# A change to a kernel

A Trainium2 kernel in Tile for eight cores. Each change is traced through the code before it is run; then its result is given, and at the end why.

## The inputs

From the reference program:

~~~python
D_MODEL = 1024
BATCH = 1
SEQ = 256
DEPTH = 4
CTX_LEN = 256
GRID_W = 64
N_MIXERS = 3
N_HEADS = 16
HEAD_DIM = D_MODEL // N_HEADS
ATTN_SCALE = HEAD_DIM ** -0.5
WIN_ROWS_MAX = 8
WIN_COLS = 16
RPB_ROWS = 2 * WIN_ROWS_MAX - 1
RPB_COLS = 2 * WIN_COLS - 1
CONF_KERNEL = 31
SHORT_KERNEL = 3
D_FF = 4 * D_MODEL
N_MOD = 6
EPS = 1e-6
N_NA = (DEPTH + 2) // 3
N_CONF = (DEPTH + 1) // 3
N_SC = DEPTH // 3
kernel_name = "hybrid_na_conformer_shortconv_dit"
_first_inputs = setup_float32
_narrow_inputs = setup_float32
~~~

The reference program's inputs, by name, type and shape, before any split over the cores:

~~~text
x: bfloat16 [1, 256, 1024]
c: bfloat16 [1, 1024]
ctx: bfloat16 [1, 256, 1024]
c_ctx: bfloat16 [1024]
mod_w: bfloat16 [4, 1024, 6144]
mod_b: bfloat16 [4, 6144]
norm1_g: bfloat16 [4, 1024]
norm2_g: bfloat16 [4, 1024]
mlp_w1: bfloat16 [4, 1024, 4096]
mlp_w2: bfloat16 [4, 4096, 1024]
na_wqkv: bfloat16 [2, 1024, 3072]
na_wo: bfloat16 [2, 1024, 1024]
na_rpb: bfloat16 [2, 16, 15, 31]
cv_w1: bfloat16 [1, 1024, 2048]
cv_b1: bfloat16 [1, 2048]
cv_dw: bfloat16 [1, 31, 1024]
cv_dwb: bfloat16 [1, 1024]
cv_ln_g: bfloat16 [1, 1024]
cv_ln_b: bfloat16 [1, 1024]
cv_w2: bfloat16 [1, 1024, 1024]
cv_b2: bfloat16 [1, 1024]
sc_win: bfloat16 [1, 1024, 3072]
sc_conv: bfloat16 [1, 3, 1024]
sc_wout: bfloat16 [1, 1024, 1024]
final_g: bfloat16 [1024]
~~~

## The kernel

This version passes the check below.

~~~python
import dataclasses
import ml_dtypes
import numpy as np
import concourse.bass as bass
from concourse import mybir
BF = mybir.dt.bfloat16
F32 = mybir.dt.float32
ALU = mybir.AluOpType
ACT = mybir.ActivationFunctionType
AX = mybir.AxisListType
T = 256
EPS = 1e-6
FILL = 0.6
NEG = -1e30
LAT, CTX = 0, 1
CORES = ("core_a", "core_b", "hbm")
def input_shard_spec():
    ax = CORES
    return {
        "x": (None, None, ax),
        "ctx": (None, None, ax),
        "mod_w": (None, None, ax),
        "mod_b": (None, ax),
        "norm1_g": (None, ax),
        "norm2_g": (None, ax),
        "mlp_w1": (None, None, ax),
        "mlp_w2": (None, ax, None),
        "na_wo": (None, None, ax),
        "na_rpb": (None, ax, None, None),
        "cv_dw": (None, None, ax),
        "cv_dwb": (None, ax),
        "cv_ln_g": (None, ax),
        "cv_ln_b": (None, ax),
        "cv_w2": (None, None, ax),
        "cv_b2": (None, ax),
        "sc_conv": (None, None, ax),
        "sc_wout": (None, None, ax),
        "final_g": (ax,),
    }
R_C, R_CC, R_MODB, R_N1, R_N2, N_EARLY = 0, 8, 16, 40, 44, 48
R_FG, R_DWB, R_LNG, R_LNB, R_B2, R_B1, R_DW, R_SC, N_ROWS = 48, 49, 50, 51, 52, 53, 55, 86, 89
def _consts():
    ident = np.eye(128, dtype=np.float32)
    flip = np.zeros((128, 128), np.float32)
    for h in range(2):
        for q in range(64):
            flip[h * 64 + 63 - q, h * 64 + q] = 8.0
    mask = np.zeros((128, 64), np.float32)
    for p in range(128):
        qc = 63 - p % 64
        lo = min(max(qc - 8, 0), 48)
        for kc in range(64):
            if not lo <= kc < lo + 16:
                mask[p, kc] = NEG
    return np.concatenate([ident, flip, mask], axis=1).astype(ml_dtypes.bfloat16)
class Wait:
    def __init__(self, us, hot=True):
        self.us, self.hot = us, hot
class Kern:
    def __init__(self, tc, ins, outs):
        self.tc, self.nc, self.ins, self.out = tc, tc.nc, ins, outs[0]
        self.uid = 0
    def mm(self, shape=(128, 512), dt=F32):
        return self.pmm.tile(list(shape), dt, tag="mm", name="mm")
    def sm(self, shape, dt=F32):
        return self.psm.tile(list(shape), dt, tag="sm", name="sm")
    def wk(self, shape, dt, tag, bufs=2):
        return self.work.tile(list(shape), dt, tag=tag, name=tag, bufs=bufs)
    def next_sem(self):
        s = self.cc.sems[self.uid]
        self.uid += 1
        return s
    def send(self, pairs):
        sem = self.next_sem()
        total = 0
        for dst, src, pat in pairs:
            kw = {"rearrange": pat[1]} if pat[0] == "a2a" else {"repeat": pat[1]}
            total += self.cc.remote_dma_broadcast_einops(dst[:], src, remote_sem=sem, **kw)
        return sem, total, [d[:] for d, _, _ in pairs]
    def arrive(self, sent):
        sem, total, dsts = sent
        self.cc.wait_inc(sem, total, acquire=dsts, expected_ns=2500)
    def paced(self, inst, depth):
        q = self.loads
        if depth and len(q) >= depth:
            self.tc.add_manual_dep(
                inst.ins, q[-depth].ins.name,
                mybir.DependencyInfo(mybir.DependencyClass.Sync, mybir.DependencyReason.DATA),
                reason="load pacing")
        q.append(inst)
    def load_weights(self):
        nc, ins, W = self.nc, self.ins, self.wpool
        pid = nc.sync.partition_id()
        own = bass.ds(pid * 128, 128)
        self.loads, depth = [], 0
        def ld(out, in_):
            self.paced(nc.sync.dma_start(out=out, in_=in_), depth)
        def mod(l):
            t = self.mpool.tile([128, 8, 768], BF, tag="modw", name="modw")
            for a in range(3):
                for b in range(2):
                    ld(
                        out=t[:, 4 * b:4 * b + 4, a * 256:(a + 1) * 256],
                        in_=ins["mod_w"][l, b * 512:(b + 1) * 512, a * 256:(a + 1) * 256].rearrange(
                            "(k p) c -> p k c", p=128))
            self.modw[l] = t
        def strided(src, nb, name):
            t = W.tile([128, 8, nb, 128], BF, name=name, tag="win", bufs=3)
            for k in range(8):
                ld(
                    out=t[:, k], in_=src[k * 128:(k + 1) * 128, :].rearrange("p (j c) -> p j c", j=nb)[:, :, own])
            return t
        def plain(src, kt, n, name, parts=2):
            t = W.tile([128, kt, n], BF, name=name, tag=name[:2], bufs=4 if n == 128 else 3)
            s = src.rearrange("(k p) c -> p k c", p=128)
            st = kt // parts
            for a in range(parts):
                ld(out=t[:, a * st:(a + 1) * st], in_=s[:, a * st:(a + 1) * st])
            return t
        def mlp(l):
            self.w1[l] = plain(ins["mlp_w1"][l], 8, 512, f"w1_{l}", 4)
            self.w2[l] = plain(ins["mlp_w2"][l], 4, 1024, f"w2_{l}", 4)
        self.modw, self.w1, self.w2, self.wqkv, self.wo = {}, {}, {}, {}, {}
        mod(0)
        depth = 4
        self.wqkv[0] = strided(ins["na_wqkv"][0], 3, "wqkv0")
        self.load_rpb(0)
        depth = 3
        self.wo[0] = plain(ins["na_wo"][0], 8, 128, "wo0")
        mlp(0)
        depth = 2
        mod(1)
        self.load_late()
        self.cvw1 = strided(ins["cv_w1"][0], 2, "cvw1")
        self.cvw2 = plain(ins["cv_w2"][0], 8, 128, "wo_cv")
        mlp(1)
        mod(2)
        self.load_rpb(1)
        self.scw = strided(ins["sc_win"][0], 3, "scw")
        self.scwo = plain(ins["sc_wout"][0], 8, 128, "wo_sc")
        mlp(2)
        mod(3)
        self.wqkv[1] = strided(ins["na_wqkv"][1], 3, "wqkv1")
        self.wo[1] = plain(ins["na_wo"][1], 8, 128, "wo1")
        mlp(3)
    def load_small(self):
        nc, ins, C = self.nc, self.ins, self.cpool
        cf = C.tile([128, 320], BF, name="constb")
        table = nc.inline_tensor(_consts(), "consts")
        rows = C.tile([N_EARLY, 128], BF, name="rows")
        xin = C.tile([128, 2, 2, 128], BF, name="xin")
        nc.sync.dma_start(out=rows[R_C:R_C + 8, :], in_=ins["c"][0].rearrange("(r c) -> r c", c=128))
        nc.sync.dma_start(out=rows[R_CC:R_CC + 8, :], in_=ins["c_ctx"][:].rearrange("(r c) -> r c", c=128))
        nc.sync.dma_start(out=cf[:], in_=table[:, :])
        nc.scalar.dma_start(out=rows[R_MODB:R_MODB + 24, :], in_=ins["mod_b"][:, :].rearrange("l (m c) -> (l m) c", c=128))
        nc.scalar.dma_start(out=rows[R_N1:R_N1 + 4, :], in_=ins["norm1_g"][:, :])
        nc.scalar.dma_start(out=rows[R_N2:R_N2 + 4, :], in_=ins["norm2_g"][:, :])
        nc.scalar.dma_start(out=xin[:, CTX], in_=ins["ctx"][0].rearrange("(t p) c -> p t c", p=128))
        nc.scalar.dma_start(out=xin[:, LAT], in_=ins["x"][0].rearrange("(t p) c -> p t c", p=128))
        self.cf, self.rows0, self.xin = cf, rows, xin
    def load_rpb(self, sl):
        nc, ins = self.nc, self.ins
        b = self.cpool.tile([128, 7, 64], BF, name=f"rpb{sl}")
        for h in range(2):
            base = ins["na_rpb"][sl, h]
            ap = dataclasses.replace(base, offset=base.offset + 4 * 31 + 15 - 63, ap=[[1, 64], [31, 7], [1, 64]])
            nc.sync.dma_start(out=b[h * 64:(h + 1) * 64], in_=ap)
        self.bias[sl] = b
    def load_late(self):
        nc, ins, C = self.nc, self.ins, self.cpool
        rows = C.tile([N_ROWS - N_EARLY, 128], BF, name="rows1")
        def put(r, n, src):
            nc.sync.dma_start(out=rows[r - N_EARLY:r - N_EARLY + n, :], in_=src)
        pid = nc.sync.partition_id()
        put(R_FG, 1, ins["final_g"][:].rearrange("(r c) -> r c", r=1))
        put(R_DWB, 1, ins["cv_dwb"][:, :])
        put(R_LNG, 1, ins["cv_ln_g"][:, :])
        put(R_LNB, 1, ins["cv_ln_b"][:, :])
        put(R_B2, 1, ins["cv_b2"][:, :])
        put(R_B1, 2, ins["cv_b1"][0].rearrange("(j c) -> j c", j=2)[:, bass.ds(pid * 128, 128)])
        put(R_DW, 31, ins["cv_dw"][0])
        put(R_SC, 3, ins["sc_conv"][0])
        self.rows1 = rows
    def prepare(self):
        nc, C = self.nc, self.cpool
        cf, rows, xin = self.cf, self.rows0, self.xin
        self.identb = cf[:, 0:128]
        self.flip = cf[:, 128:256]
        self.maskf = cf[:, 256:320]
        self.onesb = C.tile([128, 1], BF, name="onesb")
        nc.vector.memset(self.onesb[:], 1.0)
        self.onesf = C.tile([128, 1], F32, name="onesf")
        nc.vector.memset(self.onesf[:], 1.0)
        self.eps = C.tile([128, 1], F32, name="eps")
        nc.vector.memset(self.eps[:], EPS)
        self.avg8 = C.tile([8, 128], F32, name="avg8")
        nc.vector.memset(self.avg8[:], 1.0 / 1024.0)
        ps = self.sm([128, N_EARLY], BF)
        nc.tensor.transpose(ps[:], rows[:], self.identb[0:N_EARLY, 0:N_EARLY])
        self.pc = C.tile([128, N_ROWS], F32, name="pc")
        nc.vector.tensor_copy(self.pc[:, 0:N_EARLY], ps[:])
        craw = self.pc[:, R_C:R_C + 16]
        th = C.tile([128, 16], F32, name="cth")
        nc.vector.tensor_scalar(th[:], craw, -80.0, None, ALU.max)
        nc.scalar.activation(th[:], th[:], ACT.Exp, scale=-1.0)
        nc.vector.tensor_scalar(th[:], th[:], 1.0, None, ALU.add)
        nc.vector.reciprocal(th[:], th[:])
        nc.vector.tensor_tensor(th[:], craw, th[:], ALU.mult)
        self.cs = C.tile([128, 2, 16], BF, name="cs")
        nc.vector.tensor_copy(self.cs[:, 0], th[:])
        nc.vector.tensor_tensor(self.cs[:, 1], th[:], self.cs[:, 0], ALU.subtract)
        self.x = {}
        for s in (CTX, LAT):
            px = self.sm([128, 2, 128], BF)
            for t in range(2):
                nc.tensor.transpose(px[:, t], xin[:, s, t, :], self.identb)
            x = self.wk([128, T], F32, f"x{s}", 3)
            nc.vector.tensor_copy(x[:], px[:].rearrange("p t c -> p (t c)"))
            self.x[s] = x
    def mask(self, sl):
        b = self.bias[sl][:]
        self.nc.gpsimd.tensor_tensor(b, b, self.maskf[:, None, :].to_broadcast([128, 7, 64]), ALU.add)
    def late_consts(self):
        nc, C = self.nc, self.cpool
        n = N_ROWS - N_EARLY
        ps = self.sm([128, n], BF)
        nc.tensor.transpose(ps[:], self.rows1[:], self.identb[0:n, 0:n])
        nc.vector.tensor_copy(self.pc[:, N_EARLY:N_ROWS], ps[:])
        self.diag = C.tile([128, 31, 128], BF, name="diag")
        self.diag3 = C.tile([128, 3, 128], BF, name="diag3")
        yield 0.2
        for j in range(34):
            d, r = (self.diag[:, j], R_DW + j) if j < 31 else (self.diag3[:, j - 31], R_SC + j - 31)
            if j % 2:
                nc.scalar.activation(d, self.identb, ACT.Copy, scale=self.pc[:, r:r + 1])
                yield Wait(0.3, hot=False)
            else:
                nc.vector.tensor_scalar(d, self.identb, self.pc[:, r:r + 1], None, ALU.mult)
    def mod(self, l):
        nc, C = self.nc, self.cpool
        ps = self.sm([128, 6, 4])
        w = self.modw[l]
        cs = self.cs[:].rearrange("p e (s k) -> p (e s) k", s=2)
        for m in range(6):
            for k in range(8):
                nc.tensor.matmul(ps[:, m, :], w[:, k, m * 128:(m + 1) * 128], cs[:, :, k],
                                 start=k == 0, stop=k == 7)
        snd = C.tile([128, 6, 2], F32, name=f"modsnd{l}")
        for s in (LAT, CTX):
            nc.vector.tensor_tensor(snd[:, :, s], ps[:, :, s], self.pc[:, R_MODB + 6 * l:R_MODB + 6 * l + 6], ALU.add)
            nc.vector.tensor_tensor(snd[:, :, s], ps[:, :, 2 + s], snd[:, :, s], ALU.add)
        sent = self.send([(self.modall[l], snd[:].rearrange("p m s -> p (m s)"), ("ag", "R p f -> S p R f"))])
        yield Wait(3.0)
        self.arrive(sent)
        own = C.tile([128, 6, 2], F32, name=f"modown{l}")
        v = self.modall[l][:].rearrange("p r (m s) -> p (r m) s", s=2).rearrange("p (j b) s -> p b j s", b=8)
        nc.vector.tensor_copy(own[:], v[:, bass.ds(self.pid_v, 1)].rearrange("p b j s -> p (b j) s"))
        gs = C.tile([128, 2, 2], F32, name=f"gs{l}")
        for n, (row, j) in enumerate(((R_N1, 1), (R_N2, 4))):
            nc.vector.tensor_scalar(gs[:, n, :], own[:, j, :], 1.0, self.pc[:, row + l:row + l + 1], ALU.add, ALU.mult)
        self.gs[l], self.own[l] = gs, own
    def rsqrt(self, out, in_):
        nc = self.nc
        n = in_.shape[-1]
        lg = self.wk([128, T + 2], F32, "f", 10)
        nc.scalar.activation(lg[:, 0:n], in_, ACT.Ln, bias=self.eps[:])
        nc.scalar.activation(out, lg[:, 0:n], ACT.Exp, scale=-0.5)
    def send_norm(self, s, l, n, precise=False):
        nc = self.nc
        while l not in self.own:
            yield Wait(0.3)
        x = self.x[s]
        pl = self.wk([128, T + 2], BF, f"pl{s}")
        nc.vector.tensor_scalar(pl[:, 0:T], x[:], self.gs[l][:, n, s:s + 1], None, ALU.mult)
        sq = self.wk([128, T], BF, f"sq{s}")
        nc.scalar.activation(sq[:], x[:], ACT.Square)
        nc.vector.tensor_copy(pl[:, T:T + 2], self.own[l][:, 3 * n, s:s + 1].to_broadcast([128, 2]))
        b = self.turn[s] = 1 - self.turn[s]
        ev, ra = self.ev[s][b], self.rows[s]
        sent = self.send([(ev, pl[:], ("ag", "R p f -> S p R f"))])
        lo = None
        if precise:
            lo = self.wk([128, T], BF, f"lo{s}", 1)
            nc.vector.scalar_tensor_tensor(lo[:], x[:], self.gs[l][:, n, s:s + 1], pl[:, 0:T], ALU.mult, ALU.subtract)
        yield Wait(0.7)
        ps = self.sm([1, T])
        nc.tensor.matmul(ps[:], self.onesb[:], sq[:], start=True, stop=True)
        row = self.wk([1, T], F32, f"row{s}", 1)
        nc.scalar.copy(row[:], ps[:])
        sent_row = self.send([(ra, row[:], ("ag", "R p f -> S (R p) f"))])
        sent_lo = self.send([(self.rv[s], lo[:], ("ag", "R p f -> S p R f"))]) if precise else None
        yield Wait(2.6, hot=False)
        self.arrive(sent)
        self.got[s] = ev, sent_row, sent_lo
    def scale_row(self, s, sent_row):
        nc = self.nc
        self.arrive(sent_row)
        pr = self.sm([128, T])
        nc.tensor.matmul(pr[:], self.avg8[:], self.rows[s][:], start=True, stop=True)
        self.rsqrt(self.R[s][:, 0:T], pr[:])
    def mms(self, lhs, rhs, n, ps=None, stop=True, cols=T):
        start = ps is None
        if start:
            ps = self.mm()
        for k in range(n):
            self.nc.tensor.matmul(ps[:, 0:cols], lhs(k), rhs(k), start=start and k == 0, stop=stop and k == n - 1)
        return ps
    def proj(self, ev, lhs, stop=True):
        return self.mms(lhs, lambda k: ev[:, k, 0:T + 1], 8, None, stop, T + 1)
    def scaled(self, ps, s):
        t = self.wk([128, T + 2], F32, "f", 10)
        self.nc.vector.tensor_tensor(t[:, 0:T + 1], ps[:, 0:T + 1], self.R[s][:, 0:T + 1], ALU.mult)
        return t
    def out_proj(self, s, pay, lhs, gate):
        b = self.turn[s] = 1 - self.turn[s]
        ev = self.ev[s][b]
        sent = self.send([(ev, pay[:], ("ag", "R p f -> S p R f"))])
        yield Wait(2.8)
        self.arrive(sent)
        ps = self.mms(lhs, lambda k: ev[:, k, 0:T], 8)
        self.add_res(s, ps[:, 0:T], gate)
        yield 1.1
    def add_res(self, s, ps, gate):
        x = self.wk([128, T], F32, f"x{s}", 3)
        self.nc.vector.scalar_tensor_tensor(x[:], ps, gate, self.x[s][:], ALU.mult, ALU.add)
        self.x[s] = x
    def mlp(self, s, l):
        nc = self.nc
        yield from self.send_norm(s, l, 1)
        ev, sent_row, _ = self.got[s]
        w1, w2 = self.w1[l], self.w2[l]
        h = self.wk([128, 4, T], BF, f"h{s}", 1)
        def up(c):
            return self.proj(ev, lambda k: w1[:, k, c * 128:(c + 1) * 128])
        def relu2(c, ps):
            t = self.scaled(ps, s)
            nc.vector.tensor_scalar(t[:, 0:T], t[:, 0:T], t[:, T:T + 1], 0.0, ALU.add, ALU.max)
            nc.scalar.activation(h[:, c], t[:, 0:T], ACT.Square)
        prev = up(0)
        yield 1.1
        self.scale_row(s, sent_row)
        for c in range(1, 4):
            cur = up(c)
            relu2(c - 1, prev)
            prev = cur
            yield 1.1
        part = self.wk([128, 8, T], BF, f"big{s}", 1)
        def down(ps, d, ks):
            for k in ks:
                nc.tensor.matmul(ps, w2[:, k, d * 128:(d + 1) * 128], h[:, k], start=k == 0, stop=k == 3)
        for half in range(2):
            d = 4 * half
            pa, pb = self.mm([128, 2, T]), self.mm([128, 2, T])
            if half == 0:
                down(pa[:, 0], d, range(3))
                relu2(3, prev)
                down(pb[:, 0], d + 1, range(3))
                yield 0.8
                down(pa[:, 0], d, (3,))
                down(pb[:, 0], d + 1, (3,))
            else:
                down(pa[:, 0], d, range(4))
                down(pb[:, 0], d + 1, range(4))
            down(pa[:, 1], d + 2, range(4))
            nc.scalar.copy(part[:, d:d + 3:2], pa[:])
            down(pb[:, 1], d + 3, range(4))
            nc.vector.tensor_copy(part[:, d + 1:d + 4:2], pb[:])
            yield 2.2 if half else 1.4
        rv = self.rv[s]
        sent = self.send([(rv, part[:], ("a2a", "R p S f -> S p R f"))])
        yield Wait(3.2)
        self.arrive(sent)
        ps = self.mms(lambda k: self.identb, lambda k: rv[:, k], 8)
        self.add_res(s, ps[:, 0:T], self.own[l][:, 5, s:s + 1])
        yield 1.1
    def qkv(self, s, l, sl, want_q):
        nc = self.nc
        precise = l == 0
        yield from self.send_norm(s, l, 0, precise)
        ev, sent_row, sent_lo = self.got[s]
        w = self.wqkv[sl]
        loq = precise and s == LAT
        def block(j, stop):
            return self.proj(ev, lambda k: w[:, k, j, :], stop)
        def low(j, ps):
            self.mms(lambda k: w[:, k, j, :], lambda k: self.rv[s][:, k], 8, ps)
        def put_k(ps):
            t = self.scaled(ps, s)
            b = t[:, T:T + 1]
            if precise:
                nc.scalar.activation(self.kTf[:, s], t[:, 0:T], ACT.Identity, bias=b)
            if s == CTX or not precise:
                nc.vector.tensor_scalar(self.kT[:, s], t[:, 0:T], b, None, ALU.add)
        def put_q(ps):
            t = self.scaled(ps, s)
            q = self.qbdf if loq else self.qbd
            for h in range(2):
                p = slice(h * 64, h * 64 + 64)
                nc.scalar.activation(q[p, :, h, :], t[p, 0:T].rearrange("p (a c) -> p a c", a=4),
                                     ACT.Identity, bias=t[p, T:T + 1])
        pk = block(1, not precise)
        yield 1.1
        self.scale_row(s, sent_row)
        pv = block(2, True)
        yield 1.5
        if not precise:
            put_k(pk)
        t = self.scaled(pv, s)
        v = self.wk([128, T], BF, f"vT{s}", 1)
        nc.scalar.activation(v[:], t[:, 0:T], ACT.Identity, bias=t[:, T:T + 1])
        if want_q:
            pq = block(0, not loq)
            yield 1.1
            if not loq:
                put_q(pq)
        if precise:
            self.arrive(sent_lo)
            low(1, pk)
            put_k(pk)
            yield 1.1
        if loq:
            low(0, pq)
            put_q(pq)
            yield 1.1
        ps = self.sm([128, 2, 128], BF)
        for c in range(2):
            nc.tensor.transpose(ps[:, c], v[:, c * 128:(c + 1) * 128], self.identb)
        nc.vector.tensor_copy(self.V[:, s], ps[:])
        self.kv.add((s, l))
        yield 0.2
    def attend(self, s, sl):
        nc = self.nc
        while (CTX, 3 * sl) not in self.kv:
            yield Wait(0.3)
        nk = 4 if s == LAT else 2
        lo = 0 if s == LAT else T
        n = nk * 128
        PT = self.wk([128, 4, 2, T], BF, f"big{s}", 1)
        full = sl == 0 and s == LAT
        qb, kb = (self.qbdf, self.kTf) if full else (self.qbd, self.kT)
        st = {}
        def scores(qr):
            S = self.mm()
            q = qb[:, qr].rearrange("p h c -> p (h c)")
            keys = kb[:].rearrange("p s t -> p (s t)")[:, lo:lo + n]
            if s == LAT:
                nc.tensor.matmul(S[:, 0:T], self.flip,
                                 self.bias[sl][:, 3 - qr:7 - qr].rearrange("p a c -> p (a c)"), start=True, stop=False)
                nc.tensor.matmul(S[:, 0:T], q, keys[:, 0:T], start=False, stop=True)
                nc.tensor.matmul(S[:, T:n], q, keys[:, T:n], start=True, stop=True)
            else:
                nc.tensor.matmul(S[:, 0:n], q, keys, start=True, stop=True)
            mx = self.wk([128, 2], F32, f"mx{s}", 4)
            nc.vector.tensor_reduce(mx[:, 0:1], S[:, 0:n], AX.X, ALU.max)
            nc.vector.tensor_scalar(mx[:, 0:1], mx[:, 0:1], -0.125, None, ALU.mult)
            P = self.wk([128, 512], BF, "P", 5)
            nc.scalar.activation(P[:, 0:n], S[:, 0:n], ACT.Exp, bias=mx[:, 0:1], scale=0.125, accum_out=mx[:, 1:2])
            st[qr] = P, mx
        def norm(qr):
            P, mx = st[qr]
            nc.vector.reciprocal(mx[:, 1:2], mx[:, 1:2])
            nc.vector.tensor_scalar(P[:, 0:n], P[:, 0:n], mx[:, 1:2], None, ALU.mult)
        def flip(qr):
            P, _ = st[qr]
            pt = self.mm([128, 4, 2, 64], BF)
            for c in range(nk):
                nc.tensor.transpose(pt[:, c].rearrange("p h q -> p (h q)"), P[:, c * 128:(c + 1) * 128], self.identb)
            dst = PT[:, 0:nk, :, qr * 64:(qr + 1) * 64]
            if qr % 2:
                nc.scalar.copy(dst, pt[:, 0:nk])
            else:
                nc.vector.tensor_copy(dst, pt[:, 0:nk])
        cost = (1.3 if full else 0.5) if s == LAT else 0.2
        scores(0)
        yield cost
        scores(1)
        norm(0)
        yield cost
        scores(2)
        norm(1)
        yield cost
        flip(0)
        yield 0.3
        scores(3)
        norm(2)
        yield cost
        flip(1)
        norm(3)
        yield 0.5
        flip(2)
        yield 0.6
        flip(3)
        yield Wait(0.5, hot=False)
        pay = self.wk([128, T + 2], BF, f"pl{s}")
        nc.gpsimd.memset(pay[:, T:T + 2], 0.0)
        for h in range(2):
            p = slice(h * 64, h * 64 + 64)
            o = self.mm()
            for c in range(nk):
                ss, cc = (LAT, c) if s == LAT and c < 2 else (CTX, c % 2)
                nc.tensor.matmul(o[p, 0:T], self.V[:, ss, cc, h * 64:(h + 1) * 64], PT[:, c, h, :],
                                 start=c == 0, stop=c == nk - 1)
            if h:
                nc.scalar.copy(pay[p, 0:T], o[p, 0:T])
            else:
                nc.vector.tensor_copy(pay[p, 0:T], o[p, 0:T])
        self.pay[s] = pay
        yield 0.3 * nk
    def sigmoid(self, z):
        nc = self.nc
        t = self.wk([128, T], F32, "f", 10)
        nc.vector.scalar_tensor_tensor(t[:], z[:], -1.0, z[:], ALU.mult, ALU.min)
        nc.scalar.activation(t[:], t[:], ACT.Exp)
        nc.scalar.activation(t[:], t[:], ACT.Ln, bias=1.0)
        yield Wait(1.2)
        nc.vector.scalar_tensor_tensor(t[:], z[:], 0.0, t[:], ALU.min, ALU.subtract)
        nc.scalar.activation(t[:], t[:], ACT.Exp)
        return t
    def conformer(self, s, l):
        nc = self.nc
        yield from self.send_norm(s, l, 0)
        ev, sent_row, _ = self.got[s]
        while not self.taps:
            yield Wait(0.3)
        w = self.cvw1
        own = self.own[l]
        pg = self.proj(ev, lambda k: w[:, k, 1, :])
        yield 1.1
        self.scale_row(s, sent_row)
        pa = self.proj(ev, lambda k: w[:, k, 0, :])
        yield 1.5
        tg = self.scaled(pg, s)
        bb = self.wk([128, 2], F32, f"bb{s}", 1)
        nc.vector.tensor_scalar(bb[:, 1:2], tg[:, T:T + 1], self.pc[:, R_B1 + 1:R_B1 + 2], None, ALU.add)
        th = self.wk([128, T], F32, "f", 10)
        nc.vector.tensor_scalar(th[:], tg[:, 0:T], bb[:, 1:2], None, ALU.add)
        th = yield from self.sigmoid(th)
        ta = self.scaled(pa, s)
        nc.vector.tensor_scalar(bb[:, 0:1], ta[:, T:T + 1], self.pc[:, R_B1:R_B1 + 1], None, ALU.add)
        u = self.upad[s]
        nc.vector.scalar_tensor_tensor(u[:, 15:15 + T], ta[:, 0:T], bb[:, 0:1], th[:], ALU.add, ALU.mult)
        gb = self.wk([128, 1], F32, f"gb{s}", 1)
        nc.vector.tensor_scalar(gb[:, 0:1], own[:, 2, s:s + 1], self.pc[:, R_B2:R_B2 + 1], None, ALU.mult)
        x2 = self.wk([128, T], F32, f"x{s}", 3)
        nc.vector.tensor_scalar(x2[:], self.x[s][:], gb[:, 0:1], None, ALU.add)
        self.x[s] = x2
        yield Wait(2.2, hot=False)
        ps = self.mm()
        for j in range(31):
            nc.tensor.matmul(ps[:, 0:T], self.diag[:, j], u[:, j:j + T], start=j == 0, stop=j == 30)
            if j % 8 == 7:
                yield 1.1
        us = self.wk([128, 2, T], F32, f"us{s}", 1)
        dwb = self.pc[:, R_DWB:R_DWB + 1]
        nc.vector.tensor_scalar(us[:, 0], ps[:, 0:T], dwb, None, ALU.add)
        nc.scalar.activation(us[:, 1], ps[:, 0:T], ACT.Square, bias=dwb)
        yield Wait(0.6)
        pst = self.sm([1, 2, T])
        for e in range(2):
            nc.tensor.matmul(pst[:, e], self.onesf[:], us[:, e], start=True, stop=True)
        row = self.wk([1, 2, T], F32, f"row{s}", 1)
        nc.scalar.copy(row[:], pst[:])
        sa = self.srow[s]
        sent = self.send([(sa, row[:].rearrange("p a t -> p (a t)"), ("ag", "R p f -> S (R p) f"))])
        yield Wait(3.0)
        self.arrive(sent)
        pm = self.sm([128, 2, T])
        for e in range(2):
            nc.tensor.matmul(pm[:, e], self.avg8[:], sa[:, e * T:(e + 1) * T], start=True, stop=True)
        yield 1.0
        d = self.wk([128, T], F32, "f", 10)
        m2 = self.wk([128, T], F32, "f", 10)
        nc.scalar.activation(m2[:], pm[:, 0], ACT.Square)
        nc.vector.tensor_tensor(d[:], us[:, 0], pm[:, 0], ALU.subtract)
        var = self.wk([128, T], F32, "f", 10)
        nc.vector.tensor_tensor(var[:], pm[:, 1], m2[:], ALU.subtract)
        nc.vector.tensor_scalar(var[:], var[:], 0.0, None, ALU.max)
        self.rsqrt(var[:], var[:])
        yield Wait(1.0)
        nc.vector.tensor_tensor(d[:], d[:], var[:], ALU.mult)
        y = self.wk([128, T], F32, "f", 10)
        nc.vector.tensor_scalar(y[:], d[:], self.pc[:, R_LNG:R_LNG + 1], self.pc[:, R_LNB:R_LNB + 1], ALU.mult, ALU.add)
        th2 = yield from self.sigmoid(y)
        yield Wait(0.4)
        pay = self.wk([128, T + 2], BF, f"pl{s}")
        nc.gpsimd.memset(pay[:, T:T + 2], 0.0)
        nc.vector.tensor_tensor(pay[:, 0:T], y[:], th2[:], ALU.mult)
        self.pay[s] = pay
    def shortconv(self, s, l):
        nc = self.nc
        yield from self.send_norm(s, l, 0)
        ev, sent_row, _ = self.got[s]
        w = self.scw
        pv = self.proj(ev, lambda k: w[:, k, 2, :])
        yield 1.1
        self.scale_row(s, sent_row)
        pc = self.proj(ev, lambda k: w[:, k, 1, :])
        yield 1.5
        tv = self.scaled(pv, s)
        v = self.wk([128, T], F32, "f", 10)
        nc.scalar.activation(v[:], tv[:, 0:T], ACT.Identity, bias=tv[:, T:T + 1])
        tcg = self.scaled(pc, s)
        u = self.cpad[s]
        nc.vector.scalar_tensor_tensor(u[:, 1:1 + T], tcg[:, 0:T], tcg[:, T:T + 1], v[:], ALU.add, ALU.mult)
        pb = self.proj(ev, lambda k: w[:, k, 0, :])
        tb = self.scaled(pb, s)
        yield 1.1
        ps = self.mm()
        for j in range(3):
            nc.tensor.matmul(ps[:, 0:T], self.diag3[:, j], u[:, j:j + T], start=j == 0, stop=j == 2)
        pay = self.wk([128, T + 2], BF, f"pl{s}")
        nc.gpsimd.memset(pay[:, T:T + 2], 0.0)
        nc.vector.scalar_tensor_tensor(pay[:, 0:T], tb[:, 0:T], tb[:, T:T + 1], ps[:, 0:T], ALU.add, ALU.mult)
        self.pay[s] = pay
        yield 0.4
    def final(self):
        nc = self.nc
        x = self.x[LAT]
        sq = self.wk([128, T], BF, "sq0")
        nc.scalar.activation(sq[:], x[:], ACT.Square)
        xf = self.wk([128, T], BF, "pl0")
        nc.vector.tensor_scalar(xf[:], x[:], self.pc[:, R_FG:R_FG + 1], None, ALU.mult)
        pss = self.sm([128, 2])
        px = self.mm([128, 2, 128], BF)
        for t in range(2):
            nc.tensor.transpose(px[:, t], xf[:, t * 128:(t + 1) * 128], self.identb)
        for t in range(2):
            nc.tensor.matmul(pss[:, t:t + 1], sq[:, t * 128:(t + 1) * 128], self.onesb[:], start=True, stop=True)
        pf = self.wk([128, T], BF, "pf", 1)
        fs = self.wk([128, 2], F32, "fs", 1)
        nc.vector.tensor_copy(pf[:, 0:T], px[:].rearrange("p t c -> p (t c)"))
        nc.scalar.copy(fs[:], pss[:])
        sent = self.send([(self.evf, pf[:], ("ag", "R p f -> S p R f")), (self.fsa, fs[:], ("ag", "R p f -> S p R f"))])
        yield Wait(3.0)
        self.arrive(sent)
        ss = self.wk([128, 2], F32, "fss", 1)
        nc.vector.tensor_reduce(
            ss[:], self.fsa[:].rearrange("p r t -> p t r"), AX.X, ALU.add)
        nc.vector.tensor_scalar(ss[:], ss[:], 1.0 / 1024.0, None, ALU.mult)
        self.rsqrt(ss[:], ss[:])
        for t in range(2):
            o = self.wk([128, 8, 128], BF, f"h{t}", 1)
            if t:
                nc.scalar.activation(o[:], self.evf[:, :, t * 128:(t + 1) * 128], ACT.Copy, scale=ss[:, t:t + 1])
            else:
                nc.vector.tensor_scalar(o[:], self.evf[:, :, t * 128:(t + 1) * 128], ss[:, t:t + 1], None, ALU.mult)
            (nc.scalar if t else nc.sync).dma_start(
                out=self.out[0, t * 128:(t + 1) * 128, :], in_=o[:].rearrange("p r c -> p (r c)"))
    def run(self):
        tc, nc = self.tc, self.nc
        from contextlib import ExitStack
        with ExitStack() as st:
            self.cpool = C = st.enter_context(tc.sbuf_pool(name="consts", bufs=1))
            self.wpool = st.enter_context(tc.sbuf_pool(name="weights", bufs=1))
            self.mpool = st.enter_context(tc.sbuf_pool(name="modw", bufs=2))
            self.work = st.enter_context(tc.sbuf_pool(name="work", bufs=2))
            self.pmm = st.enter_context(tc.psum_pool(name="pmm", bufs=5))
            self.pjunk = st.enter_context(tc.psum_pool(name="pjunk", bufs=1))
            self.psm = st.enter_context(tc.psum_pool(name="psm", bufs=2))
            self.debt = 0.0
            self.junk = self.pjunk.tile([128, 320], F32, name="junk")
            self.kv, self.taps, self.bias = set(), False, {}
            self.turn, self.gs, self.own, self.got, self.pay = [0, 0], {}, {}, {}, {}
            self.ev = [[C.tile([128, 8, T + 2], BF, name=f"ev{s}{i}") for i in range(2)] for s in range(2)]
            self.rv = [C.tile([128, 8, T], BF, name=f"rv{s}") for s in range(2)]
            self.rows = [C.tile([8, T], F32, name=f"ra{s}") for s in range(2)]
            self.srow = [C.tile([8, 2 * T], F32, name=f"sra{s}") for s in range(2)]
            self.modall = [C.tile([128, 8, 12], F32, name=f"modall{l}") for l in range(4)]
            self.evf = C.tile([128, 8, T], BF, name="evf")
            self.fsa = C.tile([128, 8, 2], F32, name="fsa")
            outs = [*self.ev[0], *self.ev[1], *self.rv, *self.rows, *self.srow, *self.modall, self.evf, self.fsa]
            self.R = [C.tile([128, T + 2], F32, name=f"R{s}") for s in range(2)]
            self.qbd = C.tile([128, 4, 2, 64], BF, name="qbd")
            self.qbdf = C.tile([128, 4, 2, 64], F32, name="qbdf")
            self.kTf = C.tile([128, 2, T], F32, name="kTf")
            self.kT = C.tile([128, 2, T], BF, name="kT")
            self.V = C.tile([128, 2, 2, 128], BF, name="V")
            self.upad = [C.tile([128, T + 30], BF, name=f"upad{s}") for s in range(2)]
            self.cpad = [C.tile([128, T + 2], BF, name=f"cpad{s}") for s in range(2)]
            self.pid_v = nc.vector.partition_id()
            self.cc = st.enter_context(tc.collective(
                replica_groups=[list(range(8))], shared_outs=[t[:] for t in outs], sems=60))
            st.enter_context(tc.manual_schedule(engines={
                mybir.EngineType.PE, mybir.EngineType.Activation, mybir.EngineType.DVE, mybir.EngineType.Pool}))
            self.load_small()
            nc.scalar.preload_act_table_set("natural_log_exp_and_others")
            self.load_weights()
            for s in range(2):
                nc.gpsimd.memset(self.R[s][:, T:T + 2], 1.0)
                nc.gpsimd.memset((self.qbd, self.qbdf)[s][:], 0.0)
                nc.gpsimd.memset(self.upad[s][:], 0.0)
                nc.gpsimd.memset(self.cpad[s][:], 0.0)
            self.prepare()
            for _ in self.mod(0):
                pass
            self.drive()
    def stream(self, s):
        for l in range(4):
            last = l == 3
            self.at[s] = l, 0
            if l % 3 == 0:
                sl = l // 3
                yield from self.qkv(s, l, sl, not last or s == LAT)
                if last and s == CTX:
                    return
                if s == LAT:
                    self.mask(sl)
                yield from self.attend(s, sl)
                w = self.wo[sl]
            else:
                yield from (self.conformer if l == 1 else self.shortconv)(s, l)
                w = self.cvw2 if l == 1 else self.scwo
            self.at[s] = l, 1
            yield from self.out_proj(s, self.pay[s], lambda k: w[:, k, :], self.own[l][:, 2, s:s + 1])
            self.at[s] = l, 2
            yield from self.mlp(s, l)
        yield from self.final()
    def upkeep(self):
        for l in range(3):
            while min(self.at.values()) < (l, 2):
                yield Wait(0.5)
            if l == 0:
                yield from self.late_consts()
                self.taps = True
            yield from self.mod(l + 1)
    def idle(self, us):
        self.debt += us * FILL
        while self.debt >= 0.17:
            self.debt -= 0.17
            self.nc.tensor.matmul(self.junk[:], self.identb, self.cf[:], start=True, stop=True)
    def drive(self):
        self.at = {LAT: (0, 0), CTX: (0, 0)}
        gens = {CTX: self.stream(CTX), LAT: self.stream(LAT), 2: self.upkeep()}
        ready = dict.fromkeys(gens, 0.0)
        hot = dict.fromkeys(gens, False)
        now = 0.0
        while gens:
            can = [g for g in gens if ready[g] <= now]
            if not can:
                then = min(ready[g] for g in gens)
                self.idle(then - now)
                now = then
                continue
            g = min(can, key=lambda g: (not hot[g], self.at.get(g, (9, 9)), ready[g]))
            try:
                got = next(gens[g])
            except StopIteration:
                del gens[g]
                if g in self.at:
                    self.at[g] = (9, 9)
                continue
            if isinstance(got, Wait):
                ready[g], hot[g] = now + got.us, got.hot
            else:
                now += got
                ready[g], hot[g] = now, False
def kernel(tc, ins, outs):
    Kern(tc, ins, outs).run()
~~~

## The check

Each version is built for the chip and then run in the instruction-level simulator with its race detector on. The run must end, and the outputs must be finite and agree with the reference within bounds. A version can fail by a data race, a semaphore race, a deadlock, NaN or inf, wrong values, a read of memory that it has not written, or a refusal by the build. The simulator fills memory that was never written with NaN and refuses most reads of bytes that still belong to an earlier tile. Tile gives a tile its slot at its first write; tiles of one tag take their slots in the order in which the code first writes them, while other ready work may be reordered; a deadlock over slots is found when the kernel is built.

## Change 1, to the kernel above

~~~diff
--- before.py
+++ after.py
@@ -73,10 +73,11 @@
     def send(self, pairs):
         sem = self.next_sem()
         total = 0
+        pairs = [(d if isinstance(d, bass.AP) else d[:], src, pat) for d, src, pat in pairs]
         for dst, src, pat in pairs:
             kw = {"rearrange": pat[1]} if pat[0] == "a2a" else {"repeat": pat[1]}
-            total += self.cc.remote_dma_broadcast_einops(dst[:], src, remote_sem=sem, **kw)
-        return sem, total, [d[:] for d, _, _ in pairs]
+            total += self.cc.remote_dma_broadcast_einops(dst, src, remote_sem=sem, **kw)
+        return sem, total, [d for d, _, _ in pairs]
     def arrive(self, sent):
         sem, total, dsts = sent
         self.cc.wait_inc(sem, total, acquire=dsts, expected_ns=2500)
@@ -195,6 +196,8 @@
         nc.vector.memset(self.eps[:], EPS)
         self.avg8 = C.tile([8, 128], F32, name="avg8")
         nc.vector.memset(self.avg8[:], 1.0 / 1024.0)
+        self.avg8b = C.tile([8, 128], BF, name="avg8b")
+        nc.vector.memset(self.avg8b[:], 1.0 / 1024.0)
         ps = self.sm([128, N_EARLY], BF)
         nc.tensor.transpose(ps[:], rows[:], self.identb[0:N_EARLY, 0:N_EARLY])
         self.pc = C.tile([128, N_ROWS], F32, name="pc")
@@ -285,18 +288,24 @@
         yield Wait(0.7)
         ps = self.sm([1, T])
         nc.tensor.matmul(ps[:], self.onesb[:], sq[:], start=True, stop=True)
-        row = self.wk([1, T], F32, f"row{s}", 1)
-        nc.scalar.copy(row[:], ps[:])
-        sent_row = self.send([(ra, row[:], ("ag", "R p f -> S (R p) f"))])
+        parts = 2 if l % 3 == 0 and n == 0 else 1
+        row = self.wk([1, 2, T], BF, f"rowb{s}", 1)
+        nc.scalar.copy(row[:, 0], ps[:])
+        if parts == 2:
+            nc.vector.tensor_tensor(row[:, 1], ps[:], row[:, 0], ALU.subtract)
+        sent_row = parts, self.send([(
+            ra[:, 0:parts].rearrange("p a t -> p (a t)"), row[:, 0:parts].rearrange("p a t -> p (a t)"), ("ag", "R p f -> S (R p) f"))])
         sent_lo = self.send([(self.rv[s], lo[:], ("ag", "R p f -> S p R f"))]) if precise else None
         yield Wait(2.6, hot=False)
         self.arrive(sent)
         self.got[s] = ev, sent_row, sent_lo
     def scale_row(self, s, sent_row):
         nc = self.nc
+        parts, sent_row = sent_row
         self.arrive(sent_row)
         pr = self.sm([128, T])
-        nc.tensor.matmul(pr[:], self.avg8[:], self.rows[s][:], start=True, stop=True)
+        for e in range(parts):
+            nc.tensor.matmul(pr[:], self.avg8b[:], self.rows[s][:, e], start=e == 0, stop=e == parts - 1)
         self.rsqrt(self.R[s][:, 0:T], pr[:])
     def mms(self, lhs, rhs, n, ps=None, stop=True, cols=T):
         start = ps is None
@@ -663,7 +672,7 @@
             self.turn, self.gs, self.own, self.got, self.pay = [0, 0], {}, {}, {}, {}
             self.ev = [[C.tile([128, 8, T + 2], BF, name=f"ev{s}{i}") for i in range(2)] for s in range(2)]
             self.rv = [C.tile([128, 8, T], BF, name=f"rv{s}") for s in range(2)]
-            self.rows = [C.tile([8, T], F32, name=f"ra{s}") for s in range(2)]
+            self.rows = [C.tile([8, 2, T], BF, name=f"ra{s}") for s in range(2)]
             self.srow = [C.tile([8, 2 * T], F32, name=f"sra{s}") for s in range(2)]
             self.modall = [C.tile([128, 8, 12], F32, name=f"modall{l}") for l in range(4)]
             self.evf = C.tile([128, 8, T], BF, name="evf")
@@ -717,7 +726,7 @@
         yield from self.final()
     def upkeep(self):
         for l in range(3):
-            while min(self.at.values()) < (l, 2):
+            while max(self.at.values()) < (l, 2):
                 yield Wait(0.5)
             if l == 0:
                 yield from self.late_consts()
@@ -741,7 +750,7 @@
                 self.idle(then - now)
                 now = then
                 continue
-            g = min(can, key=lambda g: (not hot[g], self.at.get(g, (9, 9)), ready[g]))
+            g = min(can, key=lambda g: (not hot[g], (3 * self.at[g][0] + self.at[g][1] - (1.5 if g == LAT else 0)) if g < 2 else 99, ready[g]))
             try:
                 got = next(gens[g])
             except StopIteration:
~~~

### Trace

1. The hunks in order.
 - `send` keeps a destination that is already a `bass.AP` and otherwise slices it. `wait_inc` gets the same views.
 - `prepare` adds constant `avg8b`, [8, 128] BF, set by a VectorE memset.
 - `send_norm` replaces tag `row{s}` [1, 256] F32 with new tag `rowb{s}` [1, 2, 256] BF. It sends one or two halves into `ra`.
 - `scale_row` unpacks `(parts, sent)` and runs one or two bf16 matmuls into `pr`.
 - `self.rows` becomes [8, 2, 256] BF.
 - `upkeep` waits on `max` instead of `min`.
 - `drive` has a numeric priority that favours LAT by 1.5 stages.

2. `send`. Old callers pass tiles and still get `d[:]`. The new caller passes `ra[:, 0:parts]` rearranged to [8, 256] or [8, 512]. The source is [1, 256] or [1, 512], so `R p f -> S (R p) f` gives eight rows of equal width. The number of `send` calls is unchanged, so the 60 semaphores suffice as before.

3. Row writers and readers. `nc.scalar.copy(row[:, 0], ps[:])` writes the high half. With parts 2, VectorE subtracts that half from `ps` into `row[:, 1]`: one PSUM input and one SBUF input, which the Trainium skill's PSUM page allows. ScalarE and VectorE both read the `ps` bank, but VectorE also reads `row[:, 0]`, so Tile orders it after the copy. With parts 1, `row[:, 1]` is neither written nor sent, and `range(parts)` reads only `rows[s][:, 0]`. No unwritten bytes are read.

4. Arithmetic. 1/1024 is exact in bf16. For l = 0 and 3, n = 0, two halves give about 16 bits. Elsewhere one bf16 rounding of a sum of squares is at most about 0.4%, halved by the inverse root and comparable with the bf16 payloads. The matmuls accumulate in F32, `start=e == 0`, `stop=e == parts - 1`. Values look safe.

5. Can a peer overwrite `ra` while it is being read? The next `send_norm` on a stream follows an exchange whose payload depends on `self.R[s]`, and `R` depends on the `pr` matmul that reads `ra`. A peer that has arrived at that exchange knows every core has finished that read. The halves change nothing there.

6. `upkeep` with `max`: could `mod(l+1)` wait on a load that waits on the lagging stream? `modw` has 2 slots: `modw2` needs `mod(0)` finished and `modw3` needs `mod(1)` finished, both earlier on PE. Loads ahead of `modw3` fill win slots 1 to 3, w1 and w2 slots 1 to 3, and wo slots 1 to 3, without reuse. `wqkv1` is the first win reuse and comes after `mod(3)`. `late_consts` needs `rows1`, loaded after `modw1`. No cycle. `mlp(3)` reuses w1 and w2 slots released by both streams' `mlp(0)`; LAT reaches it only after `(CTX, 3)` is in `kv`, when CTX has passed it.

7. PSUM slots under the new order. In `psm` (2 slots) only the conformer's `pm` crosses a yield. Both streams can hold one, but then both are at (1, 0), so `upkeep` is still polling for (1, 2) and makes no third request. In `pmm` (5 slots) one stream holds at most 2 across a yield, and peaks at 3 in the first half of `mlp` (`prev`, `pa`, `pb`). 3 + 2 = 5 fits.

8. Tag `P` has 5 slots and each attention holds up to 3. If ScalarE waits for a sixth, the coming `flip` transposes on PE read rows normalised already and release a slot, so this closes. The new key cannot starve CTX: each LAT poll sets `ready` 0.3 later. A three-layer lead that would overwrite `qbd` early is excluded by the 1.5-stage bias.

9. Space. The kernel holds large weights, so the sum is formed, with tiles padded to 32 bytes per partition.
 - Weights: modw 2 × 12288 = 24576; win 3 × 6144 = 18432; w1 and w2 6 × 8192 = 49152; wo 4 × 2048 = 8192. Sum 100352.
 - Constants before the change: constb 640, rows 256, xin 1024, rpb 1792, rows1 256, three single columns 96, avg8 512, pc 384, cth and cs 128, diag 7936, diag3 768, modsnd, modown and gs 640, ev 16512, rv 8192, ra 2048, sra 4096, modall 1536, evf 4096, fsa 64, R 2112, qbd 1024, qbdf 2048, kTf 2048, kT 1024, V 1024, upad 1152, cpad 1088. Sum 62496.
 - Work before the change: f 10 × 1056 = 10560; pl 2176; sq 2048; lo 1024; row 2 × 2048 = 4096; x 6144; h 4096; big 8192; vT 1024; mx 256; P 5120; bb and gb 128; us 4096; pf 512; fs and fss 64. Sum 49536.
 Total before: 212384 bytes.

10. The Trainium skill's SBUF page gives about 208 KiB usable after the 16 KiB descriptor scratch: 212992 bytes. The passing kernel fits with 608 bytes left.

11. What does the change add? `avg8b` 256 and `rowb0`, `rowb1` 2 × 1024 = 2048: 2304 bytes. Does anything shrink? `ra` stays at 1024 per tile. Tag `row{s}` stays too: the conformer still asks for `[1, 2, T]` F32 = 2048, and a tag is sized to its largest tile, so removing the [1, T] use frees nothing. One-partition tiles still reserve their bytes on every partition. New total 214688, which is 1696 above 212992.

12. Weighing. The row path, exchange ordering, slot bounds and scheduler order all close. The space sum does not: the pools stay open together under one `ExitStack`, so no region is shared. An overrun would be met first, at allocation, before any run. The reserve is a rounded figure, so doubt remains about the exact limit. The forecast is a refusal by the build for lack of SBUF space.

Verdict before the run: the build refuses it (chance of passing: 33 in 100).

### Result

The version was refused by the build.

~~~text
ValueError: Not enough space for pool "work" with 50.375 kb per partition, max_allocated=0 in MemoryType.SB. There was 48.5625 kb per partition left
Pool allocated at kernel.py:760
~~~

## Trying a fix

Steps 9 to 11 found it. Pool "work" needs 49536 + 2048 = 51584 bytes, the message's 50.375 kb; 48.5625 kb is 49728. The excess is 1856. Reusing tag `row{s}`, already 2048 bytes per stream, removes both `rowb{s}` slots and keeps the bf16 row.

~~~diff
--- before.py
+++ after.py
@@ -290,5 +290,5 @@
         nc.tensor.matmul(ps[:], self.onesb[:], sq[:], start=True, stop=True)
         parts = 2 if l % 3 == 0 and n == 0 else 1
-        row = self.wk([1, 2, T], BF, f"rowb{s}", 1)
+        row = self.wk([1, 2, T], BF, f"row{s}", 1)
         nc.scalar.copy(row[:, 0], ps[:])
         if parts == 2:
~~~

The work pool returns to 49536 bytes, 192 below the 49728 left after `avg8b`. The 1024-byte bf16 tile fits the conformer's 2048-byte slot, and one slot per stream was shared this way before the change. What remains is what the refusal hid: the partial view of `ra` as a remote destination, the rounding of single bf16 rows, and the new scheduler order. None shows a fault in the code, so passing is likely. Chance of passing: 80 in 100.

The patched version passed the check.

The run confirms that the space refusal is gone and that the halved rows, the partial view of `ra`, the `max` wait and the new priority pass together; none was tested alone, and the patched version was not run on a chip. The patch cures the fault and keeps all the change set out to do. It gives up only separate slots: `send_norm` and the conformer share one slot per stream again, as before the change.

## Why change 1 failed

The rule that decides comes from the message: a pool must fit whole in the bytes per partition that the pools before it leave. Slots of one tag are sized to its largest tile, and a new tag adds its own slots. Before the change the narrower row lay in the conformer's slot at no cost, and 448 bytes were spare. The change's growth of 2304 bytes, 2048 in "work" and 256 in "consts", exceeds them.

On a chip. The build refuses this version, so no program exists and nothing reaches a chip.

The trace in hindsight. The forecast was right. Step 11 decided it, with the sum for "work" in step 9, which agrees exactly with the size in the message.

Step 10, "608 bytes left": by the message the kernel before the change had 49984 minus 49536, so 448. Step 11, "1696 above 212992": the shortfall is 1856. Both miss by the same 160 bytes, which the printed tiles do not account for; step 12 had called the limit rounded.

Step 8's "excluded by the 1.5-stage bias" rests on a guess, since a priority among ready streams is not a bound.

The refusal settles the doubt about the limit. The patched version then passed with the change's ordering and values, so the refusal hid no second fault that the check finds.

To carry over. When a change moves a buffer to a new pool tag, check whether another user keeps the old tag at its full size, then add the new bytes per partition against the spare room, counting one-partition tiles in full.
